# A change to a kernel

A Trainium2 kernel in raw Bass. Each change is traced through the code before it is run; then its result is given, and at the end why.

## The inputs

From the reference program:

~~~python
D_MODEL = 1024
BATCH = 1
SEQ = 512
DEPTH = 1
N_Q_HEADS = 8
N_KV_HEADS = 2
GROUP = N_Q_HEADS // N_KV_HEADS
HEAD_DIM = 64
ROT_DIM = HEAD_DIM // 4
ROPE_THETA = 500000.0
WINDOW = 128
ATTN_BLOCK = 128
ATTN_WIDTH = N_Q_HEADS * HEAD_DIM
KV_WIDTH = N_KV_HEADS * HEAD_DIM
HGRN_HEADS = 4
HGRN_KEY_DIM = 128
HGRN_VAL_DIM = 128
HGRN_KEY_WIDTH = HGRN_HEADS * HGRN_KEY_DIM
HGRN_WIDTH = HGRN_HEADS * HGRN_VAL_DIM
HGRN_CHUNK = 64
IN_SIZES = (ATTN_WIDTH, KV_WIDTH, KV_WIDTH,
            HGRN_KEY_WIDTH, HGRN_KEY_WIDTH, HGRN_WIDTH, HGRN_WIDTH,
            D_MODEL, D_MODEL)
IN_WIDTH = sum(IN_SIZES)
N_GROUPS = 4
EXPERTS_PER_GROUP = 8
N_EXPERTS = N_GROUPS * EXPERTS_PER_GROUP
TOP_K = 2
EXPERT_FF = 512
MOE_BLOCK = 128
NORM_EPS = 1e-6
CHUNK = 64
N_LEFT_CHUNKS = 8
BAND = (N_LEFT_CHUNKS + 1) * CHUNK
D_MIX = D_MODEL
D_ATTN = D_MIX // 2
N_HEADS = D_ATTN // HEAD_DIM
D_POOL = D_MIX - D_ATTN
POOL_WINDOWS = (2, 4, 8, 16)
N_POOL_GROUPS = len(POOL_WINDOWS)
def setup_inputs(seed=0):
    out = dict(first_inputs(seed))
    for name, value in second_inputs(seed + 1).items():
        if name != "x":
            out[name + "_2"] = value
    return out
def setup_inputs(seed=0):
    import zlib
    import numpy as np
    out = dict(_drawn_inputs(seed))
    spreads = {}
    factors = {'q_norm_w': 4.597,
     'k_norm_w': 7.335,
     'attn_sinks': 63.709,
     'hgrn_norm_w': 2.784,
     'b_router_group': 3.224,
     'q_norm_2': 7.971,
     'k_norm_2': 7.968}
    for name, (base, spread) in spreads.items():
        noise = np.random.default_rng([zlib.crc32(name.encode()), seed]).standard_normal(out[name].shape)
        drawn = base * np.exp(spread * noise) if base else spread * noise
        out[name] = __import__('jax').numpy.asarray(drawn.astype(out[name].dtype))
    for name, factor in factors.items():
        out[name] = (out[name] * factor).astype(out[name].dtype)
    return out
~~~

## The kernel

This version passes the check below. Parts that the changes do not touch are left out, as marked.

~~~python
from contextlib import ExitStack
import concourse.bass as bass
from concourse import mybir
ALU = mybir.AluOpType
ACT = mybir.ActivationFunctionType
AX = mybir.AxisListType
F32 = mybir.dt.float32
F32R = mybir.dt.float32r
I32 = mybir.dt.int32
U32 = mybir.dt.uint32
T, D, NB = 512, 1024, 4
EPS = 1e-6
# ... lines 13 to 30 left out
        self.sem, self.by, self.n, self.at, self.known = sem, by, 0, {}, False
# ... lines 32 to 35 left out
        self.at[key] = self.n
# ... lines 37 to 39 left out
class Port:
    def __init__(self, e):
        self.e, self.past = e, {}
    def wait_ge(self, sig, key):
        v = sig.value(key)
        if self.past.get(id(sig), 0) < v:
            self.past[id(sig)] = v
            self.e.wait_ge(sig.sem, v)
# ... lines 48 to 53 left out
class Banks:
    def __init__(self):
        self.held = [False] * 8
        self.at = 0
        self.lo, self.hi = 0, 8
    def span(self, lo, hi):
        self.lo, self.hi, self.at = lo, hi, lo
    def take(self, n=1):
        for _ in range(16):
            b = self.at
            if b % n == 0 and b + n <= self.hi and not any(self.held[b:b + n]):
                break
            self.at = self.at + 1 if self.at + 1 < self.hi else self.lo
        else:
            raise ValueError("no bank is free")
        self.at = b + n if b + n < self.hi else self.lo
        return self.hold(b, n)
# ... lines 71 to 75 left out
    def give(self, b, n=1):
        for i in range(n):
            self.held[b + i] = False
class Unit:
    def __init__(self, key, src, kc, n):
# ... lines 81 to 87 stand in the diff
        self.split = self.taken = 0
        self.spread, self.rounded = False, False
    def split_hi(self):
        self.steps.append(("hi", self.first + self.split))
        self.rounded = True
    def split_lo(self):
        self.steps.append(("lo", self.first + self.split))
        self.split += 1
        self.rounded = False
    def split_to(self, j):
        while self.split < min(j, len(self.units)):
            self.split_hi()
            self.split_lo()
# ... lines 101 to 105 left out
    def take(self, key):
        u = self.taken
        assert self.units[u].key == key, (self.units[u].key, key)
        self.split_to(u + (1 if self.spread else self.nh))
        self.taken += 1
        return self.first + u
# ... lines 112 to 133 left out
    for half in range(2):
# ... lines 135 to 142 left out
INP = [("qa", 0, 512), ("kv", 512, 768), ("qh", 768, 1280), ("gh", 2304, 2816), ("fh", 1280, 1792), ("ih", 1792, 2304),
       ("za0", 2816, 3328), ("za1", 3328, 3840), ("zb0", 3840, 4352), ("zb1", 4352, 4864)]
ZS = ("za0", "za1", "zb0", "zb1")
def make_plan(I):
# ... lines 147 to 158 left out
    p4 = []
# ... lines 160 to 174 left out
def dense_steps(S, feed, key, nu, nbk, order=None):
# ... lines 176 to 199 left out
def norm_steps(name, tb):
    return [("half", name, tb), ("normed", name, tb)]
# ... lines 202 to 204 left out
    for tb in order:
# ... lines 206 to 208 left out
def schedule_mixer1(S, p1):
    feed = Feed(S, p1, 0, 2)
    banks = Banks()
# ... lines 212 to 292 left out
        todo = [(h, lv) for h in range(4) for lv in range(8)]
# ... lines 294 to 317 left out
    main = [dense_steps(S, feed, (n,), 2, 4) for n, _, _ in INP[2:]] + [branch_a()]
# ... lines 319 to 330 left out
        at = S.index(("ev", ("wo", 0), i)) + 1
# ... lines 332 to 341 left out
        at = S.index(("ev", ("wo", 1), i)) + 1
        S[at:at] = follow[i]
def schedule_moe(S, loop):
    banks = Banks()
# ... lines 346 to 368 left out
        for tb in blocks:
# ... lines 370 to 409 left out
def with_opening(tail, opening):
# ... lines 411 to 413 left out
    hi, half, normed, lo = opening[:4]
# ... lines 415 to 423 left out
def first_gate_ffn(S, feed, pre, order):
    key = (pre, "g", 0, 0)
    a, b, c, d = order
    rest = [(0, c), (0, d), (1, c), (1, d)]
# ... lines 428 to 447 left out
    for half in range(2):
        for gi, (a, b) in enumerate(FCUTS):
# ... lines 450 to 472 left out
def schedule_mixer2(S, feed, p4, first4, next_feed):
    banks = Banks()
    out_feed = Feed(S, p4, first4, 4)
# ... lines 476 to 479 left out
    main = [dense_steps(S, feed, ("in2", c), 2, 4) for c in (1, 3, 2)]
    feed.spread = True
    def wo_steps(tb):
        for c in range(2):
            for half in range(2):
                if tb == 0:
                    S.extend({(0, 0): [("turn_rows", "ffn2", 3, 4)], (0, 1): norm_steps("ffn2", 1), (1, 0): [("turn_rows", "ffn2", 2, 6)],
                              (1, 1): [("half", "ffn2", 0)]}.get((c, half), []))
                    if c and half:
                        next_feed.split_to(1)
                S.append(("wo2", tb, c, half))
                yield 1
    def turn(w):
        for j in range(4):
            b = banks.take()
            S.append(("m2_T", w, j, b))
            banks.give(b)
    def turned(n):
        for kb in range(4 - n // 2):
            b = banks.take()
            S.append(("m2_turn", n, kb, b))
            banks.give(b)
    def values(n):
# ... lines 503 to 561 stand in the diff
def program(nc, I, out):
    ctx = ExitStack()
    base = (nc.sbuf_base + 127) // 128 * 128
    end = nc.sbuf_usable_end
    KB = 1024
    ring = base
    arena = base + 64 * KB
    def at(name, off, shape, dt=F32):
        n = 4
        for s in shape[1:]:
            n *= s
        o = arena + int(off * KB)
        assert o % 32 == 0 and o + n <= end, (name, off, n, end - arena)
        return nc.alloc_sbuf_tensor_at(name, shape, dt, offset=o)
    with ctx:
        sigs = []
        def sig(name, by=1):
            s = Sig(ctx.enter_context(nc.semaphore(name)), by)
            sigs.append(s)
            return s
        PS = ctx.enter_context(nc.psum_tensor("PS", [128, 8, 512], F32))
        raw = [nc.alloc_sbuf_tensor_at(f"raw{i}", [128, 2048], F32, offset=ring + i * 8 * KB) for i in range(4)]
        hi = [nc.alloc_sbuf_tensor_at(f"hi{i}", [128, 2048], F32R, offset=ring + (4 + i) * 8 * KB) for i in range(2)]
        lo = [nc.alloc_sbuf_tensor_at(f"lo{i}", [128, 2048], F32R, offset=ring + (6 + i) * 8 * KB) for i in range(2)]
# ... lines 586 to 594 left out
        SM = at("SM", 19.25, [128, 176])
        def cst(n):
            o, w = CW[n]
            return C1[:, o:o + w]
        def bc(a, axis, shape):
            return a.unsqueeze(axis).broadcast_to(shape)
# ... lines 601 to 691 left out
        xs_f2 = [at(f"xs{tb}_ffn2", o, [128, D]) for tb, o in enumerate((104, 88, 84, 80))]
        rows = {n: at(f"row_{n}", o, [128, D]) for n, o in (("ffn1", 92), ("n2", 28), ("ffn2", 108))}
        fxh, fxl = at("xh_ffn", 48, [128, 8, T], F32R), at("xl_ffn", 64, [128, 8, T], F32R)
        fth, ftl = at("th_ffn", 80, [128, 11, T], F32R), at("tl_ffn", 102, [128, 11, T], F32R)
        sg4 = [at(f"sg{i}_ffn", 124 + 2 * i, [128, 512]) for i in range(4)]
        xs2 = at("xs2", 32, [128, NB, D])
        xh2, xl2 = at("xh2", 48, [128, 8, T], F32R), at("xl2", 64, [128, 8, T], F32R)
        qn, kn, v2 = (at(n, 80 + 8 * i, [128, NB, 512]) for i, n in enumerate(("qn2", "kn2", "v2")))
        up = at("up", 104, [128, 4, 16 + T])
        q2T, k2T = at("q2T", 112.5, [128, 4, T]), at("k2T", 120.5, [128, 4, T])
        s2 = [at("s2a", 128.5, [128, 4, T]), at("s2b", 40, [128, 4, T])]
# ... lines 703 to 709 stand in the diff
        pTh, pTl = at("pTh", 48, [128, 4, T], F32R), at("pTl", 56, [128, 4, T], F32R)
        a2h, a2l = at("a2h", 64, [128, 4, T], F32R), at("a2l", 72, [128, 4, T], F32R)
        W0 = [at(f"PP{i}", 80 + 2.0625 * i, [128, 16 + T]) for i in range(2)]
        dd = [at(f"dd{i}", 84.25 + 2 * i, [128, T]) for i in range(4)]
        ot = at("ot", 32, [128, NB, D])
        d_first, d_const, d_late, d_out = (sig("d_" + n, 16) for n in ("first", "const", "late", "out"))
        d_x = [sig(f"d_x{i}", 16) for i in range(NB)]
        d_w = [sig(f"d_w{i}", 16) for i in range(12)]
        d_z = [sig(f"d_z{i}", 16) for i in range(2)]
        d_zr = [sig(f"d_zr{i}", 16) for i in range(8)]
# ... lines 720 to 726 stand in the diff
        p_rt, a_rt, v_rt, g_rt = sig("p_route"), sig("a_route"), sig("v_route"), sig("g_route")
        p_m2, a_m2, v_m2, g_m2 = sig("p_mix2"), sig("a_mix2"), sig("v_mix2"), sig("g_mix2")
        class Moe:
            def __init__(self, n, loop):
                self.loop = loop
                self.w = [sig(f"{n}d_w{i}", 16) for i in range(12)] if loop else d_w
                self.p, self.a, self.v = sig(n + "p_moe"), sig(n + "a_moe"), sig(n + "v_moe")
        p1, p2, p3, p4, p5 = make_plan(I)
        U = p1 + p2 + p3 + p4 + p5
        first_moe, first3 = len(p1), len(p1) + len(p2)
# ... lines 737 to 744 stand in the diff
                u = U[first + j]
                r, h = j % len(raws), j % len(his)
                u.raw, u.hi, u.lo = raws[r], his[h], los[h]
                u.raw_free = at_raw[r] if j < len(raws) else split_events(first + j - len(raws))
                u.hl_free = at_hl[h] if j < len(his) else [U[first + j - len(his)].done]
        for group, first, n in ((p1, 0, len(p1)), (p2, first_moe, len(p2)), (p3, first3, len(p3)), (p5, first5, len(p5))):
            for j in range(n):
                key = group[j].key
                ui = sum(1 for q in group[:j] if q.key == key)
                if group is not p2:
                    nbk = 4 if key[0][:3] != "ffn" or key[1] == "d" else (FCUTS[key[3]][1] - FCUTS[key[3]][0]) // 128
                    group[j].done = (p_mm, (key, ui, 0 if key[0] == "ffn2" and key[1] in "gu" and key[2:] == (0, 0) else nbk - 1))
# ... lines 757 to 764 stand in the diff
            return [f(max(u for u in range(first, first + n) if (u - first) % k == i)) for i in range(k)]
        place(0, len(p1), raw[0:3], hi, lo, [[]] * 3, [[]] * 2)
        r1, h1 = ends(0, len(p1), 3, split_events), ends(0, len(p1), 2, lambda u: [U[u].done])
        hg_done = [(v_hg, ("hTl", 3)), (a_at, ("o", 7))]
        z_done = [(d_z[0], 14), (d_z[1], 15)]
        moe_raw = [raw[3], rawx, rawy, *raw[0:3], *rawz, *rawg]
        moe_first = [hg_done + z_done, hg_done, hg_done + z_done + [(p_mm, (("ba", 1), 0, 3))], *r1, h1[0], h1[1], h1[0], h1[1],
                     U[len(p1) - 1].done, U[len(p1) - 1].done]
# ... lines 773 to 788 left out
        before, experts, experts_again, after = [], [], [], []
# ... lines 790 to 810 left out
        def x_ready(port, name, tb, c):
            if name == "n1":
                port.wait_ge(d_x[tb], 0)
            elif name == "ffn1":
                port.wait_ge(main.v, ("x", NP - 1, tb, c))
            elif name == "ffn2":
                port.wait_ge(v_m2, ("x", tb, c))
            else:
                port.wait_ge(v_ev, (("ffn1" if name == "n2" else "ffn2", "d", 1, c), tb))
# ... lines 820 to 824 left out
        def operand(key):
# ... lines 826 to 848 left out
            def ready(port, k, i):
                port.wait_ge(a_norm, ("n1", "h", k))
                port.wait_ge(v_norm, ("n1", "l", k))
# ... lines 852 to 859 left out
        def sp_program(sp):
            e = sp.e
            e.dma_start(C1[:, 0:128], I["c_f32"][:, 0:128]).then_inc(*d_first(0))
            e.dma_start(SM[:, 0:68], I["c_par"]).then_inc(*d_first(1))
            for tb in range(NB):
                e.dma_start(x_sb[:, tb, :], I["x"][0, tb * 128:tb * 128 + 128, :]).then_inc(*d_x[tb](0))
            def load(u, w):
                q = U[u]
                dst = q.raw[:, 0:q.kc * q.n].rearrange("p (k n) -> p k n", k=q.kc)
                e.dma_start(dst, q.src).then_inc(*w[q.slot](u))
            for u in range(3):
                load(u, d_w)
            e.dma_start(C1[:, 128:NC1], I["c_f32"][:, 128:NC1]).then_inc(*d_const(0))
            e.dma_start(M1[:, :], I["c_m1"]).then_inc(*d_const(1))
            e.dma_start(MK[:, :], I["c_mask"]).then_inc(*d_const(2))
            e.dma_start(POS[:, :], I["positions"]).then_inc(*d_const(3))
            e.dma_start(WQK[:, :, :].rearrange("p h d -> p (h d)"),
                        I["qk_norm"].partition_broadcast(128)[:, 0, :]).then_inc(*d_const(4))
            e.dma_start(HNW[:, :], I["hgrn_norm_w"].partition_broadcast(128)[:, 0, :]).then_inc(*d_const(5))
# ... lines 879 to 887 left out
            sp.wait_ge(v_ev, ("h", "ffn2", 1, 10))
            e.dma_start(FNB[:, :], I["final_norm_2"].partition_broadcast(128)[:, 0, :]).then_inc(*d_late(0))
# ... lines 890 to 897 left out
        def sp_again(sp):
            e = sp.e
            for j, q in enumerate(p2):
                u = first_moe + j
                if j >= 12:
# ... lines 903 to 920 stand in the diff
                if c == 0:
                    pool.wait_ge(p_mm, (("zb1",), 1, 3))
                else:
                    pool.wait_ge(v_hg, ("hTl", 3))
                    pool.wait_ge(a_ev, ("z", 0, 7))
# ... lines 926 to 929 left out
            def r_load():
                pool.wait_ge(v_hg, ("hTl", 3))
                e.dma_start(n2p[:, :], I["norm2_w"].rearrange("o (p k) -> p (o k)", k=8)).then_inc(*d_r(0))
                e.dma_start(WR[:, :, :], I["w_router"]).then_inc(*d_r(1))
                e.dma_start(BR[:, :], I["b_router"].partition_broadcast(128)[:, 0, :]).then_inc(*d_r(2))
            def hg_gate():
                pool.wait_ge(a_hg, ("gs", 3))
                pool.wait_ge(d_const, 5)
# ... lines 938 to 944 stand in the diff
            yield None, {}
            def row(name):
                e.dma_start(rows[name][:, :], I[{"ffn1": "ffn1_norm_2", "n2": "mix_norm_2", "ffn2": "ffn2_norm_2"}[name]].partition_broadcast(
                    128)[:, 0, :]).then_inc(*d_row[name](0))
            pool.wait_ge(main.p, ("cols", NP // GP - 1, 7))
# ... lines 950 to 958 stand in the diff
                pool.wait_ge(d_bt, 0)
                e.tensor_tensor(Bt[:, :, 128:256], Bt[:, :, 128:256], bc(cst("cmask"), 1, [128, 8, 128]),
# ... lines 961 to 1002 stand in the diff
        def pool_again(pool):
            pass
        def pe_moe(pe, m, freed, todo):
# ... lines 1006 to 1028 left out
            def loaded(kind, i, h):
                u = first_moe + 12 * i + {"g": 0, "u": 4, "d": 8}[kind] + 2 * h
                for q in range(2):
                    pe.wait_ge(m.w[U[u + q].slot], u + q)
# ... lines 1033 to 1077 left out
        def pe_program(pe):
# ... lines 1079 to 1104 left out
            def turn_hidden(n, i, b):
# ... lines 1106 to 1136 left out
            def ev(key, i):
# ... lines 1138 to 1209 left out
            def hg_sums(h, b):
                pe.wait_ge(a_ev, (("ih",), 3))
# ... lines 1212 to 1273 left out
            pe_moe(pe, main, freed, todo)
            todo.update({"turn_rows": turn_rows, "turn_hidden": turn_hidden})
# ... lines 1276 to 1279 left out
            pe_steps(before + experts)
            yield pe_steps, freed
            def m2_T(w, j, b):
# ... lines 1283 to 1289 stand in the diff
            def m2_scores(n):
                qb, j = 3 - n // 2, n % 2
                W = (qb + 1) * 128
                pe.wait_ge(a_m2, ("T", 1, 3))
                for hh in range(4):
                    taken(4 + hh)
                for hh in range(4):
                    h = 4 * j + hh
                    p0 = (h % 2) * 64
                    x = e.matmul(PS[:, 4 + hh, 0:W], q2T[p0:p0 + 64, h // 2, qb * 128:qb * 128 + 128],
                                 k2T[p0:p0 + 64, h // 2, 0:W], start=True, stop=True)
                    freed[4 + hh] = [(v_m2, ("far" if qb > 1 else "s", n))]
                x.then_inc(*p_m2(("sc", n)))
            def m2_turn(n, kb, b):
                taken(b)
                for hh in range(4):
                    pe.wait_ge(v_m2, ("w", n, hh))
                    x = e.transpose(PS[:, b, hh * 128:hh * 128 + 128], s2[n % 2][:, hh, kb * 128:kb * 128 + 128], ident)
                x.then_inc(*p_m2(("tr", n, kb)))
                freed[b] = [(a_m2, ("P", n, kb))]
            def m2_values(n, b):
                qb, j = 3 - n // 2, n % 2
                pe.wait_ge(a_m2, ("P", n, qb))
                pe.wait_ge(a_ev, (("in2", 2), 3))
# ... lines 1314 to 1316 left out
                    o = PS[(h % 2) * 64:(h % 2) * 64 + 64, b, (hh // 2) * 128:(hh // 2) * 128 + 128]
                    for kb in range(qb + 1):
                        x = e.matmul(o, v2[:, kb, h * 64:h * 64 + 64], P2[n % 2][kb][:, hh, :], start=kb == 0, stop=kb == qb)
# ... lines 1320 to 1327 stand in the diff
            def wo2(tb, c, half):
                if half == 0:
                    taken(c)
# ... lines 1331 to 1340 stand in the diff
                    w, t = slice(kk * 512, kk * 512 + 512), slice(tb * 128, tb * 128 + 128)
                    e.matmul(PS[:, c, :], xa[:, kk, t], h[:, w], start=half + kk == 0, stop=False)
                    e.matmul(PS[:, c, :], xa[:, kk, t], l[:, w], start=False, stop=False)
                    x = e.matmul(PS[:, c, :], xb[:, kk, t], h[:, w], start=False, stop=half == 1 and kk == 3)
                x.then_inc(*p_m2(("wo2", tb, c, half)))
                freed[c] = [(v_m2, ("x", tb, c))]
            todo = {"turn_rows": turn_rows, "turn_hidden": turn_hidden, "mm": mm, "ev": ev, "m2_T": m2_T, "m2_scores": m2_scores, "m2_turn": m2_turn,
                    "m2_values": m2_values, "m2_pooled": m2_pooled, "wo2": wo2}
# ... lines 1349 to 1357 left out
        def act_moe(act, m, todo):
            e = act.e
            def cols(g, c, b):
# ... lines 1361 to 1364 left out
                e.activation(XG[g % 2][:, c, :], PS[:, b, :], ACT.Copy, scale=n2p[:, c:c + 1]).then_inc(*m.a(("XG", g, c)))
# ... lines 1366 to 1370 left out
            def turn_h(i, b):
# ... lines 1372 to 1374 left out
                e.copy(HT[:, :, :].rearrange("p j f -> p (j f)"), PS[:, b, :]).then_inc(*m.a(("HT", i)))
            def down(i, b):
# ... lines 1377 to 1380 left out
                for h in range(2):
                    e.activation(YH[:, h, :], PS[:, b + h, :], ACT.Copy, scale=ws[:, i % 8:i % 8 + 1]).then_inc(*m.a(("YH", i, h)))
            todo.update({"cols": cols, "hidden": hidden, "turn_h": turn_h, "down": down})
        def act_program(act):
            e = act.e
            def rounded(u):
# ... lines 1387 to 1391 left out
                e.copy(q.hi[:, 0:w], q.raw[:, 0:w]).then_inc(*a_hi(u))
# ... lines 1393 to 1396 left out
            def normed(name, tb):
# ... lines 1398 to 1403 left out
            def turned(name, tb, b):
                th = NORMS[name][1]
                for h in range(2):
                    act.wait_ge(p_norm, (name, tb, h))
                    if name == "ffn2":
                        act.wait_ge(p_m2, ("wo2", 0, 1, 1))
                    e.copy(th[:, 4 * h:4 * h + 4, tb * 128:tb * 128 + 128],
                           PS[:, b + h, :].rearrange("p (k t) -> p k t", k=4)).then_inc(*a_norm((name, "h", tb, h)))
            def turn_hidden(n, i, b):
                act.wait_ge(p_norm, ("hT", n, i))
                e.copy(fth[:, 0:4, i * 128:i * 128 + 128],
                       PS[:, b, :].rearrange("p (k t) -> p k t", k=4)).then_inc(*a_ev(("hT", n, i)))
# ... lines 1416 to 1423 left out
            def turn(name):
                _, wcol, th, _, _ = NORMS[name]
                for c in range(8):
                    act.wait_ge(d_first, 1)
                    act.wait_ge(p_norm, (name, c))
                    e.activation(th[:, c, :], PS[:, c, :], ACT.Copy, scale=wcol[:, c:c + 1]).then_inc(*a_norm((name, "h", c)))
# ... lines 1430 to 1440 left out
            def ev(key, i):
# ... lines 1442 to 1529 left out
            def hg_gate():
# ... lines 1531 to 1533 left out
                for h in range(4):
                    act.wait_ge(a_ev, (("fh",), h))
# ... lines 1536 to 1540 left out
            def hg_scan(h):
                e.activation(E[h][:, :], bb[:, h, :], ACT.Copy, scale=-1.0, bias=1.0).then_inc(*a_hg(("k", h)))
# ... lines 1543 to 1546 left out
            def hg_tail1(h):
# ... lines 1548 to 1554 left out
                e.activation(TK[:, :], TK[:, :], ACT.Exp, scale=-1.0).then_inc(*a_hg(("TK", h)))
                e.activation(eb[:, :], bv[:, :, 127], ACT.Exp).then_inc(*a_hg(("eb", h)))
            def at_high():
                act.wait_ge(a_at, ("o", 7))
                act.wait_ge(p_at, ("val", 7))
                for c in range(4):
                    e.copy(aTh[:, c, :], attnT[:, c, :]).then_inc(*a_hg(("aT", c)))
            def hg_tail3(h, b):
# ... lines 1563 to 1565 left out
                e.copy(KN[:, :, :].rearrange("p c k -> p (c k)"), PS[:, b, 0:384]).then_inc(*a_hg(("KN", h)))
# ... lines 1567 to 1570 left out
            def hg_var(h):
# ... lines 1572 to 1575 left out
                e.activation(hs, hs, ACT.Exp, scale=-0.5).then_inc(*a_hg(("he", h)))
            def hg_turn(h, b):
                act.wait_ge(p_hg, ("hT", h))
                e.copy(hTh[:, h, :], PS[:, b, :]).then_inc(*a_hg(("hTh", h)))
# ... lines 1580 to 1587 left out
            def hn_turn(tb):
                act.wait_ge(p_rt, ("hnT", tb, 0))
                e.copy(hnT[:, 0:4, tb * 128:tb * 128 + 128], PS[:, 4 + 2 * (tb % 2), :].rearrange("p (c t) -> p c t", c=4)).then_inc(
                    *a_rt(("hnT", tb, 0)))
            def hn_high(tb):
                act.wait_ge(v_norm, ("hn", "rs", tb))
                e.activation(hnh[:, tb, :].rearrange("t (k p) -> t k p", k=8), x_sb[:, tb, :].rearrange("t (p k) -> t k p", k=8),
                             ACT.Copy, scale=rs4[:, tb:tb + 1]).then_inc(*a_rt(("hnh", tb)))
# ... lines 1596 to 1612 left out
            yield act_steps, {}
            def m2_norm(w):
                src, qs = (qn, kn)[w], QS2[:, 32 * w:32 * w + 32]
                for i in range(NB):
                    act.wait_ge(a_ev if w else v_ev, (("in2", w), i))
                    if w:
                        act.wait_ge(v_m2, ("ss", 0, i))
                    e.activation(s2[0][:, i, :], src[:, i, :], ACT.Square).then_inc(*a_m2(("sq", w, i)))
                act.wait_ge(v_m2, ("ms", w))
# ... lines 1622 to 1628 stand in the diff
                c = S4[:, 16 * (n % 2):16 * (n % 2) + 16]
                act.wait_ge(v_m2, ("nm", n))
                for q in range(4):
                    e.activation(s[:, q, :], s[:, q, :], ACT.Exp, bias=c[:, 4 + q:5 + q],
                                 accum_out=c[:, 8 + q:9 + q]).then_inc(*a_m2(("exp", n, q)))
            def m2_turn(n, kb, b):
                act.wait_ge(p_m2, ("tr", n, kb))
                if n >= 2:
                    act.wait_ge(p_m2, ("val", n - 2))
                e.copy(P2[n % 2][kb][:, :, :].rearrange("p h q -> p (h q)"), PS[:, b, :]).then_inc(*a_m2(("P", n, kb)))
            def m2_values(n, b):
                qb, j = 3 - n // 2, n % 2
                q = slice(qb * 128, qb * 128 + 128)
                act.wait_ge(p_m2, ("val", n))
                act.wait_ge(p_mm, (("in2", 2), 1, 3))
                e.copy(a2h[:, 2 * j:2 * j + 2, q], PS[:, b, 0:256].rearrange("p (c q) -> p c q", c=2)).then_inc(*a_m2(("ah", n)))
            def m2_pooled(gi, b):
                act.wait_ge(p_m2, ("pool", gi))
                act.wait_ge(p_mm, (("in2", 2), 1, 3))
                e.activation(pTh[:, gi, :], PS[:, b, :], ACT.Copy, scale=psc[:, gi:gi + 1]).then_inc(*a_m2(("pTh", gi)))
            todo = {"half": half, "normed": normed, "turned": turned, "turn_hidden": turn_hidden, "ev": ev, "m2_norm": m2_norm, "m2_T": m2_T, "m2_scores": m2_scores,
                    "m2_turn": m2_turn, "m2_values": m2_values, "m2_pooled": m2_pooled, "hi": todo["hi"]}
            for name, *a in after:
                if name in todo:
                    todo[name](*a)
        def act_again(act):
# ... lines 1655 to 1659 left out
        def dve_moe(dve, m, todo):
# ... lines 1661 to 1668 left out
            def pick_block(g, tb):
                n = 2 * GP
                e.tensor_tensor(SE[g % 2][:, tb, :, :], bc(rkm[:, tb, n * g:n * g + n], 2, [128, n, WIN]),
                                bc(cst("iota"), 1, [128, n, WIN]), ALU.is_equal).then_inc(*m.v(("S", g, tb)))
            def weighted(i):
# ... lines 1674 to 1679 left out
                e.tensor_tensor(SW[i % 2][:, :, :].rearrange("p b (q s) -> p b q s", q=2), SE[i // GP % 2][:, :, q:q + 2, :].bitcast(F32),
                                bc(we[:, :, 2 * i:2 * i + 2], 3, [128, NB, 2, WIN]), ALU.mult).then_inc(*m.v(("SW", i)))
# ... lines 1682 to 1695 left out
            def down(i, b):
                dve.wait_ge(m.v, ("ws", i))
                for h in range(2):
                    dve.wait_ge(m.a, ("YH", i, h))
                    e.scalar_tensor_tensor(out=YL[:, h, :], in0=PS[:, b + h, :], scalar=ws[:, i % 8:i % 8 + 1],
                                           in1=YH[:, h, :].bitcast(F32), op0=ALU.mult, op1=ALU.subtract).then_inc(*m.v(("YL", i, h)))
# ... lines 1702 to 1708 left out
                         "added": added})
            return pick_block
        def dve_program(dve):
# ... lines 1712 to 1718 stand in the diff
                dve.wait_ge(a_norm, (name, "sqa", tb))
                e.tensor_scalar(msa[:, tb:tb + 1], ssa[:, tb:tb + 1], 1.0 / D, EPS, ALU.mult, ALU.add).then_inc(*v_norm((name, "msa", tb)))
            def normed(name, tb):
# ... lines 1722 to 1739 left out
            def turned(name, tb, b):
                _, th, tl, _ = NORMS[name]
                k, t = (slice(0, 4), slice(4, 8)), slice(tb * 128, tb * 128 + 128)
                for h in range(2):
                    dve.wait_ge(a_norm, (name, "h", tb, h))
                    e.tensor_tensor(tl[:, k[h], t], PS[:, b + h, :].rearrange("p (k t) -> p k t", k=4), th[:, k[h], t].bitcast(F32),
                                    ALU.subtract).then_inc(*v_norm((name, "l", tb, h)))
            def turn_hidden(n, i, b):
                t = slice(i * 128, i * 128 + 128)
                dve.wait_ge(a_ev, ("hT", n, i))
                e.tensor_tensor(ftl[:, 0:4, t], PS[:, b, :].rearrange("p (k t) -> p k t", k=4), fth[:, 0:4, t].bitcast(F32),
                                ALU.subtract).then_inc(*v_ev(("hT", n, i)))
# ... lines 1752 to 1759 left out
            def turn(name):
                _, wcol, th, tl, _ = NORMS[name]
                for c in range(8):
                    dve.wait_ge(a_norm, (name, "h", c))
                    e.scalar_tensor_tensor(out=tl[:, c, :], in0=PS[:, c, :], scalar=wcol[:, c:c + 1], in1=th[:, c, :].bitcast(F32),
                                           op0=ALU.mult, op1=ALU.subtract).then_inc(*v_norm((name, "l", c)))
# ... lines 1766 to 1791 left out
            def bounds():
                e.tensor_tensor(lm, l0, l1, ALU.max).then_inc(*v_at("lm"))
                dve.wait_ge(v_at, "lm")
                e.tensor_tensor(le0, l0, lm, ALU.subtract).then_inc(*v_at("le0"))
                e.tensor_tensor(le1, l1, lm, ALU.subtract).then_inc(*v_at("le1"))
# ... lines 1797 to 1805 left out
            def ev(key, i):
# ... lines 1807 to 1867 left out
                e.tensor_tensor(qkn[:, i, :, :], qkn[:, i, :, :], WQK[:, :, :], ALU.mult).then_inc(*v_at(("n2", i)))
# ... lines 1869 to 1919 left out
            def hg_gate():
# ... lines 1921 to 2037 left out
            def make_ones():
                dve.wait_ge(d_const, 5)
                e.tensor_copy(OU[:, 0:128], ones).then_inc(*v_rt(("ou", 0)))
                e.tensor_copy(OU[:, 128:256], cst("ustrict")).then_inc(*v_rt(("ou", 1)))
                dve.wait_ge(d_r, 2)
                dve.wait_ge(d_first, 1)
                e.tensor_tensor(WR[:, :, :], WR[:, :, :], bc(n2c, 2, [128, 8, 36]), ALU.mult).then_inc(*v_rt("wr"))
            def first_max(n, v, size, dec, m, eq, s):
# ... lines 2046 to 2048 left out
                e.tensor_tensor(eq, v, bc(m, 2, full), ALU.is_equal).then_inc(*v_rt((n, "eq")))
                dve.wait_ge(v_rt, (n, "eq"))
                e.tensor_tensor(eq, eq, bc(dec, 1, full), ALU.mult).then_inc(*v_rt((n, "order")))
# ... lines 2052 to 2054 left out
                e.tensor_tensor(eq, eq, bc(s, 2, full), ALU.is_equal).then_inc(*v_rt((n, "one")))
            def route():
# ... lines 2057 to 2060 left out
                e.tensor_tensor(ls, le, bc(g1h, 3, [128, 4, 4, 8]), ALU.mult).then_inc(*v_rt("ls"))
# ... lines 2062 to 2070 left out
                for k, o in enumerate((o1, o2)):
                    e.tensor_tensor(OO[k], bc(g1h, 3, [128, 4, 4, 8]), bc(o, 2, [128, 4, 4, 8]), ALU.mult).then_inc(*v_rt(("O", k)))
# ... lines 2073 to 2085 left out
                e.tensor_tensor(dlg, lg, bc(gm, 2, [128, 4, 4]), ALU.subtract).then_inc(*v_rt("dlg"))
# ... lines 2087 to 2090 left out
                e.tensor_tensor(e2, m2, m1, ALU.subtract).then_inc(*v_rt("e2"))
# ... lines 2092 to 2101 left out
                e.tensor_scalar(stp, cst("step8"), mxn, None, ALU.is_lt).then_inc(*v_rt("stp"))
# ... lines 2103 to 2106 left out
                for k in range(2):
                    e.tensor_tensor(Of[k], Of[k], bc(gwv[:, :, k], 2, [128, 4, 32]), ALU.mult).then_inc(*v_rt(("Ow", k)))
# ... lines 2109 to 2116 left out
            pick_block = dve_moe(dve, main, todo)
            todo.update({"lo": rest, "half": half, "normed": normed, "turned": turned})
# ... lines 2119 to 2121 left out
                        todo[name](*a)
            dve_steps(before + experts)
            yield dve_steps, {}
            def m2_norm(w):
# ... lines 2126 to 2132 stand in the diff
                e.tensor_scalar(qs, qs, 1.0 / 64, EPS, ALU.mult, ALU.add).then_inc(*v_m2(("ms", w)))
                dve.wait_ge(a_m2, ("sd", w))
                e.reciprocal(qs, qs).then_inc(*v_m2(("rq", w)))
                dve.wait_ge(v_m2, ("rq", w))
# ... lines 2137 to 2145 stand in the diff
                Wn = min(W, 256)
                Wf = W - Wn
                s = s2[n % 2][:, :, 0:W]
                c = S4[:, 16 * (n % 2):16 * (n % 2) + 16]
                dve.wait_ge(p_m2, ("sc", n))
                dve.wait_ge(g_m2, "bias")
                if n >= 2:
                    dve.wait_ge(p_m2, ("tr", n - 2, 4 - n // 2))
                e.scalar_tensor_tensor(out=s[:, :, Wf:W], in0=PS[:, 4:8, Wf:W], scalar=0.125, in1=Bt[:, 4 * j:4 * j + 4, 256 - Wn:256],
                                       op0=ALU.mult, op1=ALU.add).then_inc(*v_m2(("s", n)))
                done = "s"
                if Wf:
                    done = "far"
                    e.scalar_tensor_tensor(out=s[:, :, 0:Wf], in0=PS[:, 4:8, 0:Wf], scalar=0.125,
                                           in1=bc(bfar[:, 4 * j:4 * j + 4], 2, [128, 4, Wf]), op0=ALU.mult,
                                           op1=ALU.add).then_inc(*v_m2(("far", n)))
                dve.wait_ge(v_m2, (done, n))
                e.tensor_reduce(c[:, 0:4], s, AX.X, ALU.max).then_inc(*v_m2(("mx", n)))
                dve.wait_ge(v_m2, ("mx", n))
                e.tensor_scalar(c[:, 4:8], c[:, 0:4], -1.0, None, ALU.mult).then_inc(*v_m2(("nm", n)))
            def m2_weights(n):
# ... lines 2167 to 2169 left out
                dve.wait_ge(a_m2, ("exp", n, 3))
                e.reciprocal(c[:, 12:16], c[:, 8:12]).then_inc(*v_m2(("rl", n)))
                dve.wait_ge(v_m2, ("rl", n))
                for q in range(4):
                    e.tensor_tensor(s[:, q, :], s[:, q, :], c[:, 12 + q:13 + q].broadcast_to([128, W]),
                                    ALU.mult).then_inc(*v_m2(("w", n, q)))
            def m2_values(n, b):
                qb, j = 3 - n // 2, n % 2
                q = slice(qb * 128, qb * 128 + 128)
                dve.wait_ge(a_m2, ("ah", n))
                e.tensor_tensor(a2l[:, 2 * j:2 * j + 2, q], PS[:, b, 0:256].rearrange("p (c q) -> p c q", c=2),
                                a2h[:, 2 * j:2 * j + 2, q].bitcast(F32), ALU.subtract).then_inc(*v_m2(("al", n)))
            def m2_pooled(gi, b):
                dve.wait_ge(a_m2, ("pTh", gi))
                e.scalar_tensor_tensor(out=pTl[:, gi, :], in0=PS[:, b, :], scalar=psc[:, gi:gi + 1], in1=pTh[:, gi, :].bitcast(F32),
                                       op0=ALU.mult, op1=ALU.subtract).then_inc(*v_m2(("pTl", gi)))
            def wo2(tb, c, half):
                if half:
# ... lines 2188 to 2194 stand in the diff
                    todo[name](*a)
        def dve_again(dve):
            todo = {}
            dve_moe(dve, again, todo)
# ... lines 2199 to 2296 left out
def kernel(**inputs):
# ... lines 2298 to 2323 left out
    I = {n: nc.dram_tensor("in_" + n, a.shape, mybir.dt.from_np(a.dtype), kind="ExternalInput").ap()
# ... lines 2325 to 2329 left out
~~~

## The check

Each version is built for the chip and then run in the instruction-level simulator with its race detector on. The run must end, and the outputs must be finite and agree with the reference within bounds. A version can fail by a data race, a semaphore race, a deadlock, NaN or inf, wrong values, a read of memory that it has not written, or a refusal by the build. The simulator fills memory that was never written with NaN and refuses most reads of bytes that still belong to an earlier tile.

## Change 1, to the kernel above

~~~diff
--- before.py
+++ after.py
@@ -81,7 +81,6 @@
         self.key, self.src, self.kc, self.n = key, src, kc, n
         self.raw = self.hi = self.lo = self.slot = self.done = None
         self.raw_free, self.hl_free = [], []
-        self.cut = kc * n
 class Feed:
     def __init__(self, steps, units, first, ahead):
         self.steps, self.units, self.first, self.nh = steps, units, first, ahead
@@ -503,59 +502,83 @@
         b = banks.take()
         S.append(("m2_values", n, b))
         banks.give(b)
-    def pooled(gi):
-        b = banks.take()
-        S.append(("m2_pooled", gi, b))
-        banks.give(b)
+    def split_out(j):
+        S.append(("hi", first4 + j))
+        S.append(("lo", first4 + j))
     def side():
         S.append(("m2_norm", 0))
-        yield 6
+        yield 4
         turn(0)
-        yield 2
+        yield 4
         S.append(("m2_norm", 1))
-        yield 6
+        yield 3
         turn(1)
+        yield 1
         S.append(("m2_scores", 0))
         yield 2
-        S.append(("m2_pool",))
-        yield 2
+        S.append(("m2_scores", 1))
+        yield 1
         S.append(("m2_weights", 0))
-        S.append(("m2_scores", 1))
-        yield 2
+        yield 1
         turned(0)
+        yield 1
+        S.extend([("m2_scores", 2), ("m2_pool", 0), ("m2_pool", 1)])
+        yield 1
         S.append(("m2_weights", 1))
-        S.append(("m2_scores", 2))
-        yield 2
+        yield 1
         turned(1)
+        S.append(("m2_scores", 3))
+        yield 1
+        S.extend([("m2_pool", 2), ("m2_pool", 3), ("m2_row",), ("m2_weights", 2)])
+        yield 1
+        S.append(("m2_weights", 3))
+        yield 1
+        split_out(0)
+        yield 1
+        split_out(2)
         yield 100
+        for gi in range(4):
+            S.append(("m2_pooled", gi, 4 + gi))
         banks.span(2, 4)
-        pooled(0)
-        pooled(1)
-        S.append(("m2_weights", 2))
-        S.append(("m2_scores", 3))
         values(0)
         values(1)
-        pooled(2)
-        pooled(3)
-        out_feed.split_to(2)
+        split_out(1)
         turned(2)
-        out_feed.split_to(4)
+        split_out(3)
         main.append(wo_steps(3))
         yield 1
-        for n in range(4, 10):
-            if n == 8:
-                S.extend(norm_steps("ffn2", 3) + norm_steps("ffn2", 2))
-            if n - 1 < 8:
-                S.append(("m2_weights", n - 1))
-            if n < 8:
-                S.append(("m2_scores", n))
-            values(n - 2)
-            if n % 2:
-                main.append(wo_steps(3 - (n - 2) // 2))
-            yield 1
-            if n - 1 < 8:
-                turned(n - 1)
-            yield 1
+        turned(3)
+        S.append(("m2_scores", 4))
+        yield 1
+        values(2)
+        values(3)
+        S.append(("m2_scores", 5))
+        yield 1
+        S.append(("m2_weights", 4))
+        yield 1
+        main.append(wo_steps(2))
+        turned(4)
+        S.extend([("m2_weights", 5), ("m2_scores", 6)])
+        yield 1
+        turned(5)
+        values(4)
+        S.append(("m2_scores", 7))
+        yield 1
+        values(5)
+        S.append(("m2_weights", 6))
+        yield 1
+        turned(6)
+        S.append(("m2_weights", 7))
+        yield 1
+        main.append(wo_steps(1))
+        turned(7)
+        S.extend(norm_steps("ffn2", 3))
+        yield 1
+        values(6)
+        values(7)
+        S.extend(norm_steps("ffn2", 2))
+        yield 3
+        main.append(wo_steps(0))
     interleave(main, side())
     S.extend([("turned", "ffn2", 3, 4), ("normed", "ffn2", 0), ("turned", "ffn2", 2, 6)])
     next_feed.split_to(2)
@@ -703,7 +726,7 @@
         P2 = [[at(f"P2{i}{k}", o, [128, 4, 128]) for k, o in enumerate(os)]
               for i, os in enumerate(((136.5, 138.5, 140.5, 24), (26, 28, 30, 92.25)))]
         Bt = at("Bt", 32, [128, 8, 256])
-        QW = at("QW", 21, [128, 2, 64])
+        qkw = SM[:, 173:175]
         QS2 = at("QS2", 21.5, [128, 64])
         S4 = at("S4", 21.75, [128, 32])
         PW = at("PW", 22, [128, 4, 128])
@@ -720,7 +743,7 @@
         d_row = {n: sig("d_row_" + n, 16) for n in ("ffn1", "n2", "ffn2")}
         d_r, d_b, d_bt = sig("d_router", 16), sig("d_small", 16), sig("d_bias", 16)
         p_norm, a_norm, v_norm = sig("p_turned"), sig("a_norm"), sig("v_norm")
-        a_hi, v_lo, g_lo = sig("a_rounded"), sig("v_rest"), sig("g_rest")
+        a_hi, v_lo = sig("a_rounded"), sig("v_rest")
         p_mm, a_ev, v_ev = sig("p_product"), sig("a_evicted"), sig("v_evicted")
         p_at, a_at, v_at = sig("p_attn"), sig("a_attn"), sig("v_attn")
         p_hg, a_hg, v_hg, g_hg = sig("p_hgrn"), sig("a_hgrn"), sig("v_hgrn"), sig("g_hgrn")
@@ -737,8 +760,6 @@
         first4 = first3 + len(p3)
         first5 = first4 + len(p4)
         def split_events(u):
-            if U[u].cut < U[u].kc * U[u].n:
-                return [(a_hi, u), (v_lo, u), (g_lo, u)]
             return [(a_hi, u), (v_lo, u)]
         def place(first, n, raws, his, los, at_raw, at_hl):
             for j in range(n):
@@ -757,8 +778,6 @@
         main, again = Moe("", False), Moe("l_", True)
         for u in p2:
             u.done = (main.p, u.key)
-        for u in p4:
-            u.cut = 1024
         for j, u in enumerate(p4):
             u.done = (p_m2, ("wo2", 0, j // 2, j % 2))
         def ends(first, n, k, f):
@@ -903,18 +922,8 @@
                     sp.wait_ge(again.p, p2[earlier_unit(j)].key)
                 dst = q.raw[:, 0:q.kc * q.n].rearrange("p (k n) -> p k n", k=q.kc)
                 e.dma_start(dst, q.src).then_inc(*again.w[q.slot](u))
-        def pool_split(pool):
-            def rest(u):
-                q = U[u]
-                if q.cut == q.kc * q.n:
-                    return
-                c, w = q.cut, q.kc * q.n
-                pool.wait_ge(a_hi, u)
-                pool.e.tensor_tensor(q.lo[:, c:w], q.raw[:, c:w], q.hi[:, c:w].bitcast(F32), ALU.subtract).then_inc(*g_lo(u))
-            return rest
         def pool_program(pool):
             e = pool.e
-            rest = pool_split(pool)
             def z_load(c):
                 pool.wait_ge(d_z[0], 14)
                 pool.wait_ge(d_z[1], 15)
@@ -938,7 +947,7 @@
                 for h in range(4):
                     gv = gs[:, :, h * 128:h * 128 + 128]
                     e.tensor_tensor(gv, gv, bc(HNW[:, :], 1, [128, NB, 128]), ALU.mult).then_inc(*g_hg(("gs", h)))
-            todo = {"z_load": z_load, "r_load": r_load, "hg_gate": hg_gate, "lo": rest}
+            todo = {"z_load": z_load, "r_load": r_load, "hg_gate": hg_gate}
             for name, *a in before + experts:
                 if name in todo:
                     todo[name](*a)
@@ -950,9 +959,10 @@
             row("ffn1")
             pool.wait_ge(main.p, ("back", NP - 1, 3, 1))
             row("n2")
-            e.dma_start(QW[:, 0, :], I["q_norm_2"].partition_broadcast(128)[:, 0, :]).then_inc(*d_b(0))
-            e.dma_start(QW[:, 1, :], I["k_norm_2"].partition_broadcast(128)[:, 0, :]).then_inc(*d_b(1))
-            e.dma_start(PW[:, :, :], I["pool_w_2"][0].rearrange("g c d -> c g d")).then_inc(*d_b(2))
+            for w, name in enumerate(("q_norm_2", "k_norm_2")):
+                for h in range(2):
+                    e.dma_start(qkw[64 * h:64 * h + 64, w:w + 1], I[name].rearrange("o d -> d o")).then_inc(*d_b((w, h)))
+            e.dma_start(PW[:, :, :], I["pool_w_2"][0].rearrange("g c d -> c g d")).then_inc(*d_b("pool"))
             def m2_bias():
                 pool.wait_ge(v_norm, ("n2", "l", 3, 1))
                 e.dma_start(Bt[:, :, :], I["rel_tile"]).then_inc(*d_bt(0))
@@ -961,42 +971,10 @@
                                 ALU.add).then_inc(*g_m2("bias"))
                 pool.wait_ge(v_ev, (("ffn1", "d", 1, 1), 3))
                 e.memset(up[:, :, 0:16], 0.0).then_inc(*g_m2("up0"))
-            def m2_norm(w):
-                src = (qn, kn)[w]
-                for i in (1, 3):
-                    v = src[:, i, :].rearrange("p (h d) -> p h d", h=8)
-                    pool.wait_ge(v_m2, ("n1", w, i))
-                    pool.wait_ge(d_b, 2)
-                    e.tensor_tensor(v, v, bc(QW[:, w, :], 1, [128, 8, 64]), ALU.mult).then_inc(*g_m2(("n2", w, i)))
-            def m2_pool():
-                pool.wait_ge(a_m2, ("T", 1, 3))
-                for q, w in enumerate(W0):
-                    e.memset(w[:, 0:16], 0.0).then_inc(*g_m2(("w0", q)))
-                pool.wait_ge(a_ev, (("in2", 3), 3))
-                pool.wait_ge(g_m2, "up0")
-                pool.wait_ge(g_m2, ("w0", 1))
-                for gi in range(4):
-                    cur = up[:, gi, :]
-                    for k in range(gi + 1):
-                        d = 1 << k
-                        nx = W0[k % 2]
-                        if k:
-                            pool.wait_ge(g_m2, ("win", gi, k - 1))
-                        elif gi:
-                            pool.wait_ge(g_m2, ("dd", gi - 1))
-                        e.tensor_tensor(nx[:, 16:16 + T], cur[:, 16:16 + T], cur[:, 16 - d:16 - d + T],
-                                        ALU.add).then_inc(*g_m2(("win", gi, k)))
-                        cur = nx
-                    pool.wait_ge(g_m2, ("win", gi, gi))
-                    e.tensor_scalar(dd[gi][:, :], cur[:, 16:16 + T], 1.0 / (2 << gi), None, ALU.mult).then_inc(*g_m2(("mean", gi)))
-                    pool.wait_ge(g_m2, ("mean", gi))
-                    e.tensor_tensor(dd[gi][:, 0:16], cur[:, 16:32], cst("rc16")[:, gi * 16:gi * 16 + 16],
-                                    ALU.mult).then_inc(*g_m2(("edge", gi)))
-                    pool.wait_ge(g_m2, ("edge", gi))
-                    e.tensor_tensor(dd[gi][:, :], dd[gi][:, :], up[:, gi, 16:16 + T], ALU.subtract).then_inc(*g_m2(("dd", gi)))
-                pool.wait_ge(g_m2, ("dd", 3))
+            def m2_row():
+                pool.wait_ge(v_m2, ("dd", 3))
                 row("ffn2")
-            todo = {"m2_bias": m2_bias, "m2_norm": m2_norm, "m2_pool": m2_pool, "lo": rest}
+            todo = {"m2_bias": m2_bias, "m2_row": m2_row}
             for name, *a in after:
                 if name in todo:
                     todo[name](*a)
@@ -1283,7 +1261,7 @@
                 src = (qn, kn)[w]
                 taken(b)
                 for i in range(NB):
-                    pe.wait_ge(g_m2 if i % 2 else v_m2, ("n2", w, i))
+                    pe.wait_ge(v_m2, ("n1", w, i))
                     x = e.transpose(PS[:, b, i * 128:i * 128 + 128], src[:, i, j * 128:j * 128 + 128], ident)
                 x.then_inc(*p_m2(("T", w, j)))
                 freed[b] = [(a_m2, ("T", w, j))]
@@ -1320,8 +1298,8 @@
                 x.then_inc(*p_m2(("val", n)))
                 freed[b] = [(v_m2, ("al", n))]
             def m2_pooled(gi, b):
-                pe.wait_ge(g_m2, ("dd", gi))
-                pe.wait_ge(d_b, 2)
+                pe.wait_ge(v_m2, ("dd", gi))
+                pe.wait_ge(d_b, "pool")
                 taken(b)
                 e.matmul(PS[:, b, :], PW[:, gi, :], dd[gi][:, :], start=True, stop=True).then_inc(*p_m2(("pool", gi)))
                 freed[b] = [(v_m2, ("pTl", gi))]
@@ -1331,10 +1309,8 @@
                 u = first4 + 2 * c + half
                 for s, k in split_events(u):
                     pe.wait_ge(s, k)
-                if half:
-                    pe.wait_ge(v_m2, ("pTl", 3))
-                else:
-                    pe.wait_ge(v_m2, ("al", 2 * (3 - tb) + 1))
+                pe.wait_ge(v_m2, ("pTl", 3))
+                pe.wait_ge(v_m2, ("al", 2 * (3 - tb) + 1))
                 xa, xb = ((a2h, a2l), (pTh, pTl))[half]
                 h, l = U[u].hi, U[u].lo
                 for kk in range(4):
@@ -1622,7 +1598,8 @@
                 e.activation(qs, qs, ACT.Sqrt).then_inc(*a_m2(("sd", w)))
             def m2_T(w, j, b):
                 act.wait_ge(p_m2, ("T", w, j))
-                e.copy((q2T, k2T)[w][:, j, :], PS[:, b, :]).then_inc(*a_m2(("T", w, j)))
+                act.wait_ge(d_b, "pool")
+                e.activation((q2T, k2T)[w][:, j, :], PS[:, b, :], ACT.Copy, scale=qkw[:, w:w + 1]).then_inc(*a_m2(("T", w, j)))
             def m2_scores(n):
                 W = (4 - n // 2) * 128
                 s = s2[n % 2][:, :, 0:W]
@@ -1712,7 +1689,7 @@
             e = dve.e
             def rest(u):
                 q = U[u]
-                c = q.cut
+                c = q.kc * q.n
                 dve.wait_ge(a_hi, u)
                 e.tensor_tensor(q.lo[:, 0:c], q.raw[:, 0:c], q.hi[:, 0:c].bitcast(F32), ALU.subtract).then_inc(*v_lo(u))
             def half(name, tb):
@@ -2126,7 +2103,6 @@
                 src, qs = (qn, kn)[w], QS2[:, 32 * w:32 * w + 32]
                 for i in range(NB):
                     dve.wait_ge(a_m2, ("sq", w, i))
-                    dve.wait_ge(d_b, 2)
                     e.tensor_reduce(qs[:, 8 * i:8 * i + 8], s2[0][:, i, :].rearrange("p (h d) -> p h d", h=8), AX.X,
                                     ALU.add).then_inc(*v_m2(("ss", w, i)))
                 dve.wait_ge(v_m2, ("ss", w, 3))
@@ -2137,9 +2113,33 @@
                 for i in range(NB):
                     v = src[:, i, :].rearrange("p (h d) -> p h d", h=8)
                     e.tensor_tensor(v, v, bc(qs[:, 8 * i:8 * i + 8], 2, [128, 8, 64]), ALU.mult).then_inc(*v_m2(("n1", w, i)))
-                    if i % 2 == 0:
-                        dve.wait_ge(v_m2, ("n1", w, i))
-                        e.tensor_tensor(v, v, bc(QW[:, w, :], 1, [128, 8, 64]), ALU.mult).then_inc(*v_m2(("n2", w, i)))
+            def m2_pool(gi):
+                if gi == 0:
+                    dve.wait_ge(p_m2, ("T", 0, 3))
+                    for q, w in enumerate(W0):
+                        e.memset(w[:, 0:16], 0.0).then_inc(*v_m2(("w0", q)))
+                    dve.wait_ge(v_m2, ("w0", 1))
+                    dve.wait_ge(g_m2, "up0")
+                    dve.wait_ge(p_m2, ("T", 1, 3))
+                dve.wait_ge(a_ev, (("in2", 3), gi))
+                cur = up[:, gi, :]
+                for k in range(gi + 1):
+                    d = 1 << k
+                    nx = W0[k % 2]
+                    if k:
+                        dve.wait_ge(v_m2, ("win", gi, k - 1))
+                    elif gi:
+                        dve.wait_ge(v_m2, ("dd", gi - 1))
+                    e.tensor_tensor(nx[:, 16:16 + T], cur[:, 16:16 + T], cur[:, 16 - d:16 - d + T],
+                                    ALU.add).then_inc(*v_m2(("win", gi, k)))
+                    cur = nx
+                dve.wait_ge(v_m2, ("win", gi, gi))
+                e.tensor_tensor(dd[gi][:, 0:16], cur[:, 16:32], cst("rc16")[:, gi * 16:gi * 16 + 16],
+                                ALU.mult).then_inc(*v_m2(("edge", gi)))
+                e.scalar_tensor_tensor(out=dd[gi][:, 16:T], in0=cur[:, 32:16 + T], scalar=1.0 / (2 << gi), in1=up[:, gi, 32:16 + T],
+                                       op0=ALU.mult, op1=ALU.subtract).then_inc(*v_m2(("mean", gi)))
+                dve.wait_ge(v_m2, ("edge", gi))
+                e.tensor_tensor(dd[gi][:, 0:16], dd[gi][:, 0:16], up[:, gi, 16:32], ALU.subtract).then_inc(*v_m2(("dd", gi)))
             def m2_scores(n):
                 qb, j = 3 - n // 2, n % 2
                 W = (qb + 1) * 128
@@ -2188,7 +2188,7 @@
                     v = x_sb[:, tb, c * 512:c * 512 + 512]
                     dve.wait_ge(p_m2, ("wo2", tb, c, 1))
                     e.tensor_tensor(v, v, PS[:, c, :], ALU.add).then_inc(*v_m2(("x", tb, c)))
-            todo = {"half": half, "normed": normed, "turned": turned, "turn_hidden": turn_hidden, "ev": ev, "m2_norm": m2_norm, "m2_scores": m2_scores, "m2_weights": m2_weights,
+            todo = {"half": half, "normed": normed, "turned": turned, "turn_hidden": turn_hidden, "ev": ev, "m2_norm": m2_norm, "m2_pool": m2_pool, "m2_scores": m2_scores, "m2_weights": m2_weights,
                     "m2_values": m2_values, "m2_pooled": m2_pooled, "wo2": wo2, "lo": todo["lo"]}
             for name, *a in after:
                 if name in todo:
~~~

### Trace

1. The hunks.
- `Unit.cut` and `g_lo` go. `split_events` becomes `[(a_hi, u), (v_lo, u)]`, and Pool's `pool_split` goes.
- `schedule_mixer2` is re-sequenced: `split_out` replaces `out_feed.split_to`, and `m2_pooled` uses banks 4 to 7 instead of taken banks.
- `QW` (arena 21 KB) is replaced by `qkw = SM[:, 173:175]`, loaded by four small DMAs plus `PW` on `d_b`.
- Pool's `m2_norm` and `m2_pool` go, and `m2_row` is added.
- PE waits for `v_m2 ("n1",w,i)`, `v_m2 ("dd",gi)` and `d_b "pool"`. `wo2` waits for both `pTl 3` and `al`.
- ACT's `m2_T` scales by `qkw`. DVE's `m2_norm` loses its second product and a `d_b` wait, and DVE gains `m2_pool(gi)`.

2. The split of p4. Does anything still need Pool's half of `lo`? DVE now subtracts columns 0 to `q.kc * q.n`, after `dve.wait_ge(a_hi, u)`. PE's `wo2` loops over `split_events(u)`, which names only `a_hi` and `v_lo`. The whole width is written under `v_lo`. Further uses of `cut` could only be in lines left out.

3. The q/k norm weight. After the transpose of columns `j*128` to `j*128+128`, partition p holds head 2j + p//64, element p%64. The DMAs put element d of the weight at partitions d and 64 + d, column w, so scale `qkw[:, w:w+1]` is the same product, moved behind the transpose. The source is [1, 64], turned to [64, 1], matching the destination. SM has 176 columns, so 173 and 174 are in bounds. `c_par` fills 0 to 68; other users of columns 173 and 174 would be in lines left out.

4. Semaphore `d_b`. Keys (0,0), (0,1), (1,0), (1,1) and "pool" make five increments of 16, so "pool" is 80. ACT and PE wait only for 80, which is the full sum. The Trainium skill's DMA page says only the full count means all data landed; with no intermediate wait, completion order among the five does not matter. The wait removed from DVE's reduce guarded `QW`, which DVE no longer reads. `n1` takes `qs` only.

5. DVE `m2_pool`, memory. W0 lies at 80 to 84.125 KB, dd at 84.25 to 92.25; qn is 80 to 88 and kn 88 to 96. Can the memset hit qn while PE reads it? `dve.wait_ge(p_m2, ("T", 0, 3))` precedes the memsets, which reach only 82.1 KB. `("T", 1, 3)` precedes every write to dd. ACT's squares of qn and kn finished before `n1`, which PE awaited. The borders of `up` are written by Pool under `g_m2 "up0"`, awaited at gi = 0; the body by ACT under `a_ev (("in2",3), gi)`. That the eviction index equals the group fits `up`'s [128, 4, 528] layout; the eviction code itself is left out.

6. DVE `m2_pool`, arithmetic.
- gi = 0: PP0 = up + up shifted by 1. `edge` writes dd[:, 0:16] and `mean` writes dd[:, 16:512] from cur[:, 32:528] (496 columns each) times 1/2 minus up. Then the first 16 columns subtract up after a wait on `edge`.
- gi = 1: k = 0 waits for `("dd",0)`, k = 1 waits for `("win",1,0)` and writes PP1.
- gi = 3: the steps go PP0, PP1, PP0, PP1 with shifts 1, 2, 4, 8, and the scale is 1/16.

The result is the old one with mean and subtraction fused. `("dd",gi)` is issued after `mean`; DVE's queue is strict FIFO and PE waits on the later count, so dd is whole.

7. `row("ffn2")` covers 108 to 112 KB, inside `up` (104 to 112.25). `m2_row` waits for `v_m2 ("dd",3)`, the last read of `up`.

8. Scores and s2 slots. Score n overwrites s2[n%2] after `p_m2 ("tr", n-2, 4-n//2)`. For n = 2 that is tr(0,3), emitted by `turned(0)`. For n = 4 it is tr(2,2), the last of `range(3)`. For n = 7 it is tr(5,1), the last of `range(2)`. In the list `turned(0)` precedes scores 2, `turned(1)` scores 3, `turned(2)` and `turned(3)` scores 4 and 5, `turned(4)` scores 6 and `turned(5)` scores 7. S4 columns go by the same parity: weights 0 precede scores 2, and weights 5 precede scores 7.

9. P2 reuse. ACT waits for `("val", n-2)` before overwriting. Values 0 and 1 precede `turned(2)`, 2 and 3 precede `turned(4)`, 4 precedes `turned(6)` and 5 precedes `turned(7)`. No engine waits for a later step here.

10. Banks 4 to 7 for `m2_pooled`. PE's `taken(b)` finds `("far",3)` from score 3, emitted earlier; afterwards `freed[b]` is `("pTl",gi)`, which score 4 awaits. ACT reads first (`pTh`), and DVE reads only after `a_m2 ("pTh",gi)`, so no two engines share a bank at once. `wo2` uses banks 0 and 1, values and turns 2 and 3.

11. Could early `split_out(0)` and `split_out(2)` block? They stand before `yield 100`, ahead of the last product steps of in2. Their `hl_free` lists are in lines left out. If they name an in2 unit's completion, ACT would wait on matmuls whose hi/lo were already emitted. The key-based signals tolerate the order 0, 2, 1, 3, and all four units are emitted before the `wo2` that reads them. No cycle can be shown.

12. wo and the norms. After `yield 100`, wo 3, 2 and 1 each meet four yielded steps: 1+1+1+1, 1+1+1+1, 1+3. wo 0 is appended as side ends. The old schedule also left three wo 0 steps after its last yield, so `interleave` has to drain. `xs_f2` at 80 to 92 overlaps W0 and dd, but x for any block needs `wo2`, which now always awaits `("pTl",3)`, after every pooled product. `a2h`, `a2l`, `pTh` and `pTl` keep their wait on the last in2 product.

13. Weighing. No printed line gives a race, a cycle or a wrong number. The riskiest new access is DVE's write of dd over qn and kn, closed by `dve.wait_ge(p_m2, ("T", 1, 3))`. Residual doubt lies in the free columns of SM and the unseen `hl_free` lists. The forecast is a pass.

Verdict before the run: it passes the check (chance of passing: 82 in 100).

### Result

The version passed the check. It also gave the right result on a Trainium2 chip.

## Why change 1 passed

A near version read memory that it had not written, or went out of bounds:

~~~text
RuntimeError: Attempt to read data for sbuf tensor xh2_190 (id: 147) accessed memory that's potentially conflicting with
  - pTh_212 (line 604, 
~~~

From that version to this one:

~~~diff
--- before.py
+++ after.py
@@ -503,8 +503,4 @@
         S.append(("m2_values", n, b))
         banks.give(b)
-    def pooled(gi):
-        b = banks.take()
-        S.append(("m2_pooled", gi, b))
-        banks.give(b)
     def split_out(j):
         S.append(("hi", first4 + j))
@@ -532,6 +528,4 @@
         yield 1
         turned(1)
-        pooled(0)
-        pooled(1)
         S.append(("m2_scores", 3))
         yield 1
@@ -540,10 +534,10 @@
         S.append(("m2_weights", 3))
         yield 1
-        pooled(2)
-        pooled(3)
         split_out(0)
         yield 1
         split_out(2)
         yield 100
+        for gi in range(4):
+            S.append(("m2_pooled", gi, 4 + gi))
         banks.span(2, 4)
         values(0)
@@ -1628,4 +1622,5 @@
             def m2_pooled(gi, b):
                 act.wait_ge(p_m2, ("pool", gi))
+                act.wait_ge(p_mm, (("in2", 2), 1, 3))
                 e.activation(pTh[:, gi, :], PS[:, b, :], ACT.Copy, scale=psc[:, gi:gi + 1]).then_inc(*a_m2(("pTh", gi)))
             todo = {"half": half, "normed": normed, "turned": turned, "turn_hidden": turn_hidden, "ev": ev, "m2_norm": m2_norm, "m2_T": m2_T, "m2_scores": m2_scores,
~~~

The easiest place to break is ACT's write of `pTh`. `pTh` is `at("pTh", 48, ...)` and fills arena 48 to 56 KB; `xh2` fills 48 to 64 KB, and the in2 products are made from it. `act.wait_ge(p_mm, (("in2", 2), 1, 3))` in `m2_pooled` holds the write until the last in2 product: chunks run `(1, 3, 2)`, and the Trainium skill's TensorE page says matmuls complete in program order. DVE's `pTl` (56 to 64 KB) follows through `a_m2 ("pTh", gi)`.

The near version lacked that wait and emitted `pooled(0)` to `pooled(3)` before `yield 100`, among the in2 products. Its message names a read of `xh2` conflicting with `pTh`, which is this overlap; the reading instruction is not shown, but a matmul of an in2 product is likely. The deciding rule is the simulator's refusal of bytes another tile has taken, from the message; the overlap is from the code.

The emission also moved, to after `yield 100` on banks 4 to 7. With the wait alone at the old place, ACT's in-order queue might have stopped ahead of work that the last product needs (likely, not run). Banks 4 to 7 are guarded by `taken(b)` and `("pTl",gi)`.

The trace in hindsight. The forecast was right. Step 12 closes the deciding risk in one clause, "keep their wait on the last in2 product", without stating that `pTh` and `pTl` cover the 16 KB of `xh2`; step 13 ranks dd over qn and kn as riskiest instead. Recounted: `d_b` 5 × 16 = 80, `up` 8.25 KB, `W0` to 84.125 KB, four yielded steps for each of wo 3, 2 and 1, and the tr indices 3, 2 and 1 of step 8. Steps 2, 3, 5 and 11 rested partly on left-out lines: other uses of `cut`, the SM columns, the in2 eviction and `hl_free`. The passing run and the chip run show no fault from the SM columns or the early splits.

To carry over. When a step that writes into a reused address range is moved earlier or later in a schedule, list the buffers sharing those bytes and find the wait on the last reader of each, on the writing engine itself or on an engine whose later increment it waits for (as DVE's `pTl` follows through `a_m2 ("pTh", gi)`); then check that this wait does not stand in its engine's queue ahead of work that reader needs.
